# A change to a kernel

A Trainium2 kernel in raw Bass. Each change is traced through the code before it is run; then its result is given, and at the end why.

## The inputs

From the reference program:

~~~python
D_MODEL = 1024
BATCH = 1
SEQ = 256
DEPTH = 1
GDN_HEADS = 8
GDN_DK = 64
GDN_DV = 64
GDN_CONV = 4
GDN_CHUNK = 64
NSA_HEADS = 8
NSA_KV_GROUPS = 2
NSA_HPG = NSA_HEADS // NSA_KV_GROUPS
NSA_DH = 64
NSA_BRANCHES = 3
CMP_BLOCK = 32
CMP_STRIDE = 16
SEL_BLOCK = 64
N_SELECT = 16
WINDOW = 512
NSA_QBLOCK = 64
FORCE_BONUS = 1e4
REL_BUCKETS = 32
REL_MAX_DIST = 128
PEER_HEADS = 8
PEER_NKEYS = 128
PEER_N_EXPERTS = PEER_NKEYS * PEER_NKEYS
PEER_TOPK = 16
PEER_DQ = 256
PEER_DQH = PEER_DQ // 2
PEER_TOKBLOCK = 128
GDN_QKV_W = 2 * GDN_HEADS * GDN_DK + GDN_HEADS * GDN_DV
GDN_Z_W = GDN_HEADS * GDN_DV
GDN_BETA_W = GDN_HEADS
GDN_DECAY_W = GDN_HEADS
NSA_Q_W = NSA_HEADS * NSA_DH
NSA_KV_W = NSA_BRANCHES * 2 * NSA_KV_GROUPS * NSA_DH
NSA_GATE_W = NSA_HEADS * NSA_BRANCHES
MERGE_W = 2 * D_MODEL
N_IN = GDN_QKV_W + GDN_Z_W + GDN_BETA_W + GDN_DECAY_W + NSA_Q_W + NSA_KV_W + NSA_GATE_W + MERGE_W
RMS_EPS = 1e-6
NEG = -1e30
kernel_name = 'hybrid_gdn_nsa_peer_block'
def setup_inputs(seed: int = 0) -> dict:
    key = jax.random.key(seed)
    ks = jax.random.split(key, 24)
    f32 = jnp.float32
    def nrm(k, shape, sc):
        return jax.random.normal(k, shape, f32) * sc
    L = DEPTH
    dt = jnp.exp(jax.random.uniform(ks[5], (L, GDN_HEADS), f32, math.log(1e-3), math.log(1e-1)))
    return {
        'x': nrm(ks[0], (BATCH, SEQ, D_MODEL), 1.0),
        'rel_bias': nrm(ks[1], (REL_BUCKETS, NSA_HEADS), 0.5),
        'norm_final': 1.0 + nrm(ks[2], (D_MODEL,), 0.1),
        'norm_mix': 1.0 + nrm(ks[3], (L, D_MODEL), 0.1),
        'w_in': nrm(ks[4], (L, D_MODEL, N_IN), D_MODEL ** -0.5),
        'conv_w': nrm(ks[6], (L, GDN_CONV, GDN_QKV_W), GDN_CONV ** -0.5),
        'a_log': jnp.log(jax.random.uniform(ks[7], (L, GDN_HEADS), f32, 1.0, 16.0)),
        'dt_bias': dt + jnp.log(-jnp.expm1(-dt)),
        'gdn_norm': 1.0 + nrm(ks[8], (L, GDN_DV), 0.1),
        'cmp_pe_k': nrm(ks[9], (L, CMP_BLOCK, NSA_DH), 0.5),
        'cmp_pe_v': nrm(ks[10], (L, CMP_BLOCK, NSA_DH), 0.5),
        'cmp_w_k': nrm(ks[11], (L, CMP_BLOCK, NSA_DH, NSA_DH), (CMP_BLOCK * NSA_DH) ** -0.5),
        'cmp_w_v': nrm(ks[12], (L, CMP_BLOCK, NSA_DH, NSA_DH), (CMP_BLOCK * NSA_DH) ** -0.5),
        'w_branch_a': nrm(ks[13], (L, GDN_HEADS * GDN_DV, D_MODEL), (GDN_HEADS * GDN_DV) ** -0.5),
        'w_branch_b': nrm(ks[14], (L, NSA_HEADS * NSA_DH, D_MODEL), (NSA_HEADS * NSA_DH) ** -0.5),
        'w_out': nrm(ks[15], (L, D_MODEL, D_MODEL), D_MODEL ** -0.5),
        'norm_ffn': 1.0 + nrm(ks[16], (L, D_MODEL), 0.1),
        'w_query': nrm(ks[17], (L, D_MODEL, PEER_HEADS * PEER_DQ), D_MODEL ** -0.5),
        'sub_keys': nrm(ks[18], (L, PEER_HEADS, 2, PEER_NKEYS, PEER_DQH), PEER_DQH ** -0.5),
        'expert_u': nrm(ks[19], (L, PEER_N_EXPERTS, D_MODEL), D_MODEL ** -0.5),
        'expert_v': nrm(ks[20], (L, PEER_N_EXPERTS, D_MODEL), 0.5),
    }
def setup_inputs(seed=0):
    import zlib
    import numpy as np
    out = dict(_drawn_inputs(seed))
    spreads = {}
    factors = {}
    for name, (base, spread) in spreads.items():
        noise = np.random.default_rng([zlib.crc32(name.encode()), seed]).standard_normal(out[name].shape)
        drawn = base * np.exp(spread * noise) if base else spread * noise
        out[name] = __import__('jax').numpy.asarray(drawn.astype(out[name].dtype))
    for name, factor in factors.items():
        out[name] = (out[name] * factor).astype(out[name].dtype)
    return out
~~~

## The kernel

This version passes the check below. Parts that the changes do not touch are left out, as marked.

~~~python
from contextlib import ExitStack
import concourse.bass as bass
from concourse import mybir
P = 128
T = 256
TT_ = T // P
D = 1024
KT = D // P
H = 8
HP = H // 2
DH = 64
CH = 64
# ... lines 13 to 15 left out
NCMP = (T - 32) // 16 + 1
EPS = 1e-6
NEG = -1e30
N_GDN, N_TOK, N_NSA, N_MERGE, N_CMP, N_AB, N_OUT, N_WQ, N_SK = 12, 8, 8, 16, 4, 8, 8, 16, 2
T_GDN = 0
T_TOK = T_GDN + N_GDN
T_NSA = T_TOK + N_TOK
T_MERGE = T_NSA + N_NSA
T_CMP = T_MERGE + N_MERGE
T_AB = T_CMP + N_CMP
# ... lines 26 to 33 left out
SPLIT = ([T_GDN + n for n in range(N_GDN)] + [T_NSA + n for n in range(N_NSA)]
         + [T_MERGE + n for n in range(N_MERGE)] + [T_WQ + n for n in range(N_WQ)])
M_U = len(SPLIT)
SPLIT = SPLIT + list(range(T_U, N_TILES))
C_ID, C_TRI, C_SAME, C_ONES, C_IOTA, C_LEV = 0, 128, 256, 384, 512, 640
# ... lines 39 to 48 stand in the diff
ALU = mybir.AluOpType
ACT = mybir.ActivationFunctionType
AX = mybir.AxisListType
def build(nc, x, stream, consts, params, onehot, relb, nfinal, bias_scratch, out, debug=None):
    ctx = ExitStack()
    with ctx:
        def sb(name, shape, dt=F32):
            return ctx.enter_context(nc.sbuf_tensor(name, shape, dt))
        semaphores = {}
        def sem(name):
            if name not in semaphores:
                semaphores[name] = ctx.enter_context(nc.semaphore(name))
            return semaphores[name]
        ring = sb("ring", [P, NSLOT, 1024])
        xr = sb("xr", [P, TT_, D])
        cst = sb("cst", [P, N_CONST])
        par = sb("par", [P, N_PAR])
        small = sb("small", [P, 640])
        arena = sb("arena", [P, 35200])
# ... lines 68 to 70 left out
        ps = ctx.enter_context(nc.psum_tensor("ps", [P, 8, 512], F32))
        def at(off, n):
            return arena[:, off:off + n]
        ident = cst[:, C_ID:C_ID + P]
        tri = cst[:, C_TRI:C_TRI + P]
        same = cst[:, C_SAME:C_SAME + P]
        ones = cst[:, C_ONES:C_ONES + P]
# ... lines 78 to 83 stand in the diff
        pad = at(2048, 12 * 259).rearrange("p (n t) -> p n t", n=12)
        conv = at(5160, 3072).rearrange("p (n t) -> p n t", n=12)
        kn, kb, qn, qd, kbg, vb = [
            at(2048 + 1024 * n, 1024).rearrange("p (i h d) -> p i h d", i=TT_, h=H) for n in range(6)]
        qkvt = at(8448, 3072).rearrange("p (i c) -> p i c", i=TT_)
        Tm = at(8448, 2048).rearrange("p (g h j) -> p g h j", g=4, h=HP)
        vn = at(8448, 512)
        S = at(8960, 512).rearrange("p (q e) -> p q e", q=HP)
        oaT = at(9472, 1024).rearrange("p (k t) -> p k t", k=HP)
        nsaf = at(11520, 2048).rearrange("p (n t) -> p n t", n=8)
        mg = at(13568, 4096).rearrange("p (n t) -> p n t", n=16)
        zs = at(17664, 1024).rearrange("p (i c) -> p i c", i=TT_)
        tk = at(18688, 592).rearrange("p (i c) -> p i c", i=TT_)
        BT = at(19328, 2048).rearrange("p (h j) -> p h j", h=H)
        BTrev = at(0, 2048).rearrange("p (h j) -> p h j", h=H)
        XT = at(21376, 4096).rearrange("p (x i q t) -> p x i q t", x=4, i=TT_, q=HP)
        onsa = at(21376, 1024).rearrange("p (i c) -> p i c", i=TT_)
# ... lines 101 to 103 left out
        DT = at(25472, 2048).rearrange("p (i h t) -> p i h t", i=TT_, h=H)
# ... lines 105 to 109 left out
        AbT = at(4096, 2048).rearrange("p (g h j) -> p g h j", g=4, h=HP)
        grhs = at(27520, 2048).rearrange("p (i h t) -> p i h t", i=TT_, h=H)
        kd = at(33664, 1024).rearrange("p (i h d) -> p i h d", i=TT_, h=H)
        kd_f = at(33664, 1024).rearrange("p (i c) -> p i c", i=TT_)
# ... lines 114 to 128 stand in the diff
        qT = at(16384, 4096).rearrange("p (n t) -> p n t", n=16)
# ... lines 130 to 153 left out
        sg = sm(8, 64).rearrange("p (i c) -> p i c", i=TT_)
        ga_ = sm(72, 16).rearrange("p (i h) -> p i h", i=TT_)
        gm = sm(88, 16).rearrange("p (i h) -> p i h", i=TT_)
        ge = sm(104, 16).rearrange("p (i h) -> p i h", i=TT_)
# ... lines 158 to 160 left out
        gg = sm(168, 16).rearrange("p (i h) -> p i h", i=TT_)
        ea = sm(184, 8)
        gcl = sm(192, 32).rearrange("p (i c) -> p i c", i=TT_)
        ngc = sm(224, 16).rearrange("p (i h) -> p i h", i=TT_)
        eg = sm(240, 16).rearrange("p (i h) -> p i h", i=TT_)
        neg_eg = sm(256, 16).rearrange("p (i h) -> p i h", i=TT_)
        ekd = sm(272, 16).rearrange("p (i h) -> p i h", i=TT_)
        egl = sm(288, 16).rearrange("p (i q c) -> p i q c", i=TT_, q=HP)
        ssq = sm(304, 32).rearrange("p (i c) -> p i c", i=TT_)
        rq = sm(336, 32).rearrange("p (i c) -> p i c", i=TT_)
# ... lines 171 to 178 left out
        rel = sm(576, 8)
        def par_cols(off, n):
            return par[:, off:off + n]
        def bank(b, a=0, n=512):
            return ps[:, b, a:a + n]
        def slot(n):
            return ring[:, n % NSLOT, :]
        def each(ap, n):
            return ap.unsqueeze(2).broadcast_to([ap.shape[0], ap.shape[1], n])
        def over(ap, n):
            return ap.unsqueeze(1).broadcast_to([ap.shape[0], n, ap.shape[1]])
# ... lines 190 to 195 left out
        def _(sp):
            sp.dma_start(xr[:, :, :], x.rearrange("(i p) d -> p i d", p=P)).then_inc(sem("x_in"), 16)
            sp.dma_start(cst[:, :], consts).then_inc(sem("consts_in"), 16)
            sp.dma_start(par[:, :], params).then_inc(sem("params_in"), 16)
            sp.dma_start(E[0:33, :], onehot).then_inc(sem("onehot_in"), 16)
            sp.dma_start(rel[0:33, :], relb).then_inc(sem("onehot_in"), 16)
            def load(n):
                sp.dma_start(slot(n), stream[n]).then_inc(sem(f"slot{n % NSLOT}_in"), 16)
            for n in range(T_U + NSLOT):
                if n >= NSLOT:
                    old = n - NSLOT
                    if old in SPLIT:
                        sp.wait_ge(sem("lo_ready"), 2 * SPLIT.index(old) + 2)
# ... lines 209 to 214 stand in the diff
                    sp.wait_ge(sem("lo_ready"), turn * (2 * NSLOT) + 2 * (M_U + s + 1))
                    sp.dma_start(slot(n), stream[turn * NSLOT + n]).then_inc(sem(f"slot{n % NSLOT}_in"), 16)
            sp.wait_ge(sem("out_ready"), TT_)
            sp.dma_start(out.rearrange("(i p) d -> p i d", p=P), xr[:, :, :]).then_inc(sem("stored"), 16)
            sp.wait_ge(sem("stored"), 16)
        @block.tensor
        def _(pe):
            def mm(o, lhsT, rhs, start=True, stop=True):
                return pe.matmul(o, lhsT, rhs, start=start, stop=stop, skip_group_check=True)
            def arrived(n):
                pe.wait_ge(sem(f"slot{n % NSLOT}_in"), 16 * (n // NSLOT + 1))
            pe.wait_ge(sem("consts_in"), 16)
# ... lines 227 to 241 left out
                    m.then_inc(sem("tiles_used" if half else "half_used"), 1)
            def project(n, tile):
                if n >= 4:
                    pe.wait_ge(sem("proj_evac"), n - 3)
                by_h(n % 4, SPLIT.index(tile))
# ... lines 247 to 249 left out
            for k in range(N_TOK):
# ... lines 251 to 256 left out
                m.then_inc(sem("tiles_used"), 1)
            for n in range(N_NSA):
                project(N_GDN + n, T_NSA + n)
            for f in range(6):
                part, i = f // 2, f % 2
                pe.wait_ge(sem("silu_done"), 4 * (part + 1))
                pe.wait_ge(*[(sem("z_evac"), 1), (sem("tok_evac"), 1), (sem("z_evac"), 2), (sem("tok_evac"), 2),
                             (sem("tt_evac"), 1), (sem("tt_evac"), 2)][f])
# ... lines 265 to 360 stand in the diff
                    m = mm(bank(n % 2, b * nk, nk), nsaf[rows, h % 4, i * P:(i + 1) * P],
                           nsaf[rows, 5 + b, 0:nk], start=(b == 0))
                m.then_inc(sem("s_done"), 1)
# ... lines 364 to 372 stand in the diff
                m.then_inc(sem("pT_done"), 1)
            def nsa_values(n):
# ... lines 375 to 380 stand in the diff
                               tk[:, j, 40 + 128 * b + DH * g:][:, 0:DH], start=(h == 0 and j == 0), stop=(j == i))
# ... lines 382 to 476 left out
                m.then_inc(sem("tiles_used"), 1)
# ... lines 478 to 484 left out
                m.then_inc(sem("tiles_used"), 1)
# ... lines 486 to 511 left out
                        m.then_inc(sem("tiles_used" if f % 4 == 3 else "key_sc_done"), 1)
# ... lines 513 to 534 left out
                    m.then_inc(sem("tiles_used" if half else "half_used"), 1)
# ... lines 536 to 571 left out
        def _(act):
            def tile_done(n):
                act.wait_ge(sem("tiles_used"), n + 1)
            def split(ms, past=0):
                n = SPLIT[ms]
                for half in range(2):
                    cols = slice(512 * half, 512 * half + 512)
                    act.wait_ge(sem(f"slot{n % NSLOT}_in"), past * (16 // NSLOT) + 16 * (n // NSLOT + 1))
                    if ms >= 2:
                        if half == 0:
                            act.wait_ge(sem("half_used"), past + (ms - 1))
                        else:
                            act.wait_ge(sem("tiles_used"), past + (SPLIT[ms - 2] + 1))
                    act.activation(wsplit[:, ms % 2, 0, cols], slot(n)[:, cols], ACT.Copy)\
                       .then_inc(sem("hi_ready"), 1)
            def split_h(turn):
                for f in range(4):
                    i, half = f // 2, f % 2
                    act.wait_ge(sem("hT_ready"), 4 * turn + f + 1)
# ... lines 591 to 599 stand in the diff
            for n in range(N_GDN + 2):
                if n < N_GDN:
                    tile_done(T_GDN + n)
                    act.activation(pad[:, n, 3:259], bank(n % 4, 0, T), ACT.Copy).then_inc(sem("proj_evac"), 1)
# ... lines 604 to 610 left out
            tile_done(T_TOK + N_TOK - 1)
            for i in range(TT_):
                act.activation(zs[:, i, :], bank(4 + 2 * i), ACT.Silu).then_inc(sem("z_evac"), 1)
            for n in range(N_NSA):
# ... lines 615 to 624 stand in the diff
                tile_done(T_MERGE + n)
                act.activation(mg[:, n, :], bank((N_GDN + N_NSA + n) % 4, 0, T), ACT.Sigmoid)\
# ... lines 627 to 664 stand in the diff
                    nk = P * (i + 1)
                    act.wait_ge(sem("s_ready"), n + 1)
                    for b in range(2):
                        m = act.activation(Sb[:, n % 2, b * nk:(b + 1) * nk], Sb[:, n % 2, b * nk:(b + 1) * nk], ACT.Exp,
# ... lines 669 to 690 left out
            for c in range(T // CH):
                rows = slice(CH * (c % 2), CH * (c % 2) + CH)
# ... lines 693 to 724 left out
                act.wait_ge(sem("tiles_used"), group * GROUP + (T_U + first + s + 1))
# ... lines 726 to 753 left out
                act.wait_ge(sem("tiles_used"), group * GROUP + (T_V + s))
# ... lines 755 to 774 left out
            act.wait_ge(sem("tiles_used"), N_TILES)
# ... lines 776 to 780 left out
        def _(dve):
            chain = [0]
            def link(m):
                chain[0] += 1
                m.then_inc(sem("dve_chain"), 1)
                dve.wait_ge(sem("dve_chain"), chain[0])
            tt, ts, stt = dve.tensor_tensor, dve.tensor_scalar, dve.scalar_tensor_tensor
            def tile_done(n):
                dve.wait_ge(sem("tiles_used"), n + 1)
# ... lines 790 to 806 left out
            def split_h(turn):
                for f in range(4):
# ... lines 809 to 811 left out
                    tt(hsplit[:, 1, part[0], part[1]], hT[:, part[0], part[1]],
                       hsplit[:, 0, part[0], part[1]].bitcast(F32), ALU.subtract).then_inc(sem("hT_split"), 1)
            split_h(0)
            for n in range(N_GDN):
                dve.wait_ge(sem("proj_evac"), n + 1)
# ... lines 817 to 827 left out
            dve.wait_ge(sem("tok_evac"), TT_)
# ... lines 829 to 845 stand in the diff
            link(tt(gz, ge, gr, ALU.mult))
            link(tt(gt, gz, gz, ALU.mult))
            link(ts(gp, gt, 1.0 / 17, None, ALU.mult))
            for k in range(15, 1, -2):
                link(stt(out=gp, in0=gp, scalar=1.0 / k, in1=gt, op0=ALU.add, op1=ALU.mult))
# ... lines 851 to 856 stand in the diff
            dve.wait_ge(sem("tt_done"), 6)
            dve.wait_ge(sem("sg_ready"), 1)
            def heads(i, part):
                return qkvt[:, i, 512 * part:512 * part + 512].rearrange("p (h d) -> p h d", h=H)
# ... lines 861 to 898 stand in the diff
                tt(kbg[:, i], kb[:, i], each(neg_eg[:, i, :], DH), ALU.mult)
                link(tt(kd[:, i], kn[:, i], each(ekd[:, i, :], DH), ALU.mult))
            for i in range(TT_):
                dve.wait_ge(sem("DT_exp"), i + 1)
                link(tt(DT[:, i], DT[:, i], over(tri, H), ALU.mult))
            for r in range(8):
                which, i, p = r // 4, (r // 2) % 2, r % 2
                dve.wait_ge(sem("am_done"), r + 1)
# ... lines 907 to 926 stand in the diff
            for i in range(TT_):
                dve.wait_ge(sem("pc_exp"), i + 1)
                link(dve.tensor_reduce(sums[:, i, :, 0], pc[:, i, :, 0:NCMP], AX.X, ALU.add))
                tt(pc[:, i], pc[:, i], over(cmask[:, i, :], H), ALU.mult).then_inc(sem("pc_ready"), 1)
            def branch_gates(i, b0, b1):
                gates = sg[:, i, 8:32].rearrange("p (h b) -> p h b", h=H)
                link(dve.reciprocal(coef[:, i, :, b0:b1], sums[:, i, :, b0:b1]))
                link(tt(coef[:, i, :, b0:b1], coef[:, i, :, b0:b1], gates[:, :, b0:b1], ALU.mult))
# ... lines 935 to 943 stand in the diff
                dve.wait_ge(sem("s_done"), n + 1)
# ... lines 945 to 947 left out
                stt(out=s, in0=bank(n % 2, 0, 2 * nk).rearrange("p (b j) -> p b j", b=2), scalar=DH ** -0.5,
                    in1=over(BT[:, h, T - nk:T], 2), op0=ALU.mult, op1=ALU.add).then_inc(sem("s_evac"), 1)
                dve.wait_ge(sem("s_evac"), n + 1)
                dve.tensor_reduce(mx[:, n, :], s, AX.X, ALU.max, negate=True).then_inc(sem("s_ready"), 1)
            dve.wait_ge(sem("pT_done"), TT_ * H)
            dve.wait_ge(sem("pv_done"), TT_ * H)
            for i in range(TT_):
# ... lines 955 to 960 left out
                tt(onsa[:, i, :], onsa[:, i, :], Sb[:, 1, :], ALU.add).then_inc(sem("onsa_ready"), 1)
# ... lines 962 to 967 left out
            for c in range(T // CH):
                rows = slice(CH * (c % 2), CH * (c % 2) + CH)
# ... lines 970 to 1128 left out
        def _(pool):
            def rest(ms, past=0):
                for half in range(2):
                    cols = slice(512 * half, 512 * half + 512)
                    pool.wait_ge(sem("hi_ready"), past * 2 + (2 * ms + half + 1))
                    pool.tensor_tensor(wsplit[:, ms % 2, 1, cols], slot(SPLIT[ms])[:, cols],
                                       wsplit[:, ms % 2, 0, cols].bitcast(F32), ALU.subtract)\
# ... lines 1136 to 1166 stand in the diff
                    .then_inc(sem("TT0_part"), 1)
                pool.wait_ge(sem("TT0_part"), g + 1)
                pool.tensor_tensor(TT[:, g], over(ident, HP), TT[:, g], ALU.subtract).then_inc(sem("TT0_ready"), 1)
# ... lines 1170 to 1189 left out
def _constants():
# ... lines 1191 to 1201 left out
    c[:, C_FLIP:C_FLIP + P] = (k + i) == P - 1
# ... lines 1203 to 1221 stand in the diff
    w_in = a["w_in"][0]
    stream = np.zeros((N_TILES, P, 1024), np.float32)
    def by_columns(w, cols, first):
# ... lines 1225 to 1250 left out
    par = np.zeros((P, N_PAR), np.float32)
# ... lines 1252 to 1272 left out
    scratch = nc.dram_tensor("bias_scratch", (H, N_E1), F32, kind="Internal").ap()
    build(nc, bias_scratch=scratch, out=out, **aps)
    r = run_bass_kernel_spmd(nc, [{"in_" + k: np.ascontiguousarray(v) for k, v in arrays.items()}], core_ids=[0])
    return r.results[0]["out"].reshape(1, T, D)
~~~

## The check

Each version is built for the chip and then run in the instruction-level simulator with its race detector on. The run must end, and the outputs must be finite and agree with the reference within bounds. A version can fail by a data race, a semaphore race, a deadlock, NaN or inf, wrong values, a read of memory that it has not written, or a refusal by the build. The simulator fills memory that was never written with NaN and refuses most reads of bytes that still belong to an earlier tile.

## Change 1, to the kernel above

~~~diff
--- before.py
+++ after.py
@@ -39,10 +39,12 @@
 N_LEV = 6
 C_CMASK = C_LEV + N_LEV * 128
 C_FLIP = C_CMASK + 32
-N_CONST = C_FLIP + 128
+C_HEAD = C_FLIP + 128
+C_GROUP = C_HEAD + H
+N_CONST = C_GROUP + P
 R_NM, R_NF, R_CW, R_PE, R_ALOG, R_DT, R_GN = 0, 8, 16, 64, 128, 136, 144
 N_PAR = 208
-N_E1, N_E2 = 384, 511
+N_E1 = 384
 F32 = mybir.dt.float32
 F32R = mybir.dt.float32r
 U32 = mybir.dt.uint32
@@ -78,6 +80,8 @@
         iota = cst[:, C_IOTA:C_IOTA + P]
         level = cst[:, C_LEV:C_LEV + N_LEV * P].rearrange("p (l j) -> p l j", l=N_LEV)
         flip = cst[:, C_FLIP:C_FLIP + P]
+        head_of = cst[:, C_HEAD:C_HEAD + H]
+        group_rows = cst[:, C_GROUP:C_GROUP + P]
         cmask = cst[:, C_CMASK:C_CMASK + 32].rearrange("p (i n) -> p i n", i=TT_)
         hT = at(0, 2048).rearrange("p (k t) -> p k t", k=KT)
         Yb = at(0, 2048).rearrange("p (g h j) -> p g h j", g=4, h=HP)
@@ -114,15 +118,15 @@
         Sb = at(3072, 1024).rearrange("p (b j) -> p b j", b=2)
         PT = at(26496, 1024).rearrange("p (b j) -> p b j", b=2)
         vcbd = at(10496, 512)
-        kcmpT = at(11008, 16)
-        vcs = at(11024, 128)
-        bcmp = at(34688, 256).rearrange("p (i h n) -> p i h n", i=TT_, h=H)
+        kcmpT = at(11008, 32)
+        vcs = at(11040, DH)
+        kc2 = at(8448, P)
         pc = at(34944, 256).rearrange("p (i h n) -> p i h n", i=TT_, h=H)
         pc_f = at(34944, 256).rearrange("p (i c) -> p i c", i=TT_)
         pcT = at(11152, 256).rearrange("p (i t) -> p i t", i=TT_)
-        rrs = at(32600, 384)
-        E = at(25472, N_E1 + N_E2)
-        kcpe = at(31616, 960).rearrange("p (s l n) -> p s l n", s=2, l=32)
+        rrs = at(26400, 384)
+        E = at(25472, N_E1)
+        kcbd = at(31616, 2048).rearrange("p (s l g n) -> p s l g n", s=2, l=32, g=2)
         junk = at(27520, 2048).rearrange("p (i c) -> p i c", i=TT_)
         sq = at(29568, 2048).rearrange("p (i c) -> p i c", i=TT_)
         act_w = at(0, NKEYS * T).rearrange("p (e t) -> p e t", e=NKEYS)
@@ -209,6 +213,14 @@
                     else:
                         sp.wait_ge(sem("tiles_used"), old + 1)
                 load(n)
+                if n == T_MERGE + 4:
+                    sp.wait_ge(sem("bias_read"), 1)
+                    sp.dma_start(bias_scratch, rrs[0:H, :]).then_inc(sem("bias_row_out"), 16)
+                if n == T_CMP + 3:
+                    sp.wait_ge(sem("bias_row_out"), 16)
+                    sp.wait_ge(sem("tiles_used"), T_CMP)
+                    sp.dma_start(BTrev, bass.AP(bias_scratch.tensor, 0, [[1, P], [N_E1, H], [1, T]]))\
+                        .then_inc(sem("BTrev_in"), 16)
             with sp.Fori(0, (N_TILES - T_U) // NSLOT - 1, 1) as turn:
                 for s in range(NSLOT):
                     n = T_U + NSLOT + s
@@ -265,96 +277,101 @@
                 for j in range(4):
                     m = pe.transpose(bank(4 + f % 4, j * P, P), conv[:, part * 4 + j, i * P:(i + 1) * P], ident)
                 m.then_inc(sem("tt_done"), 1)
-            project(N_GDN + N_NSA, T_MERGE)
-            pe.wait_ge(sem("onehot_in"), 32)
-            pe.wait_ge(sem("tt_evac"), 6)
-            mm(bank(4, 0, N_E1)[0:H], rel[0:33, :], E[0:33, 0:N_E1]).then_inc(sem("bias_row_done"), 1)
-            for i in range(TT_):
-                for n in range(NCMP):
-                    k = N_E1 + 224 - 16 * n + P * i
-                    m = mm(bank(5, (i * NCMP + n) * H, H), E[0:33, k:k + P], rel[0:33, :],
-                           start=(i == 0 and n == 0))
-            m.then_inc(sem("bias_cmp_done"), 1)
-            for n in range(1, N_MERGE):
-                project(N_GDN + N_NSA + n, T_MERGE + n)
-            pe.wait_ge(sem("g_ready"), 1)
-            pe.wait_ge(sem("bias_read"), 3)
-            for i in range(TT_):
-                mm(bank(4, 16 * i, 8), tri, gg[:, i, :], start=(i == 0))
-                m = mm(bank(4, 16 * i + 8, 8), same, gg[:, i, :], start=False)
-            m.then_inc(sem("gcl_done"), 1)
-            for i in range(TT_):
+            def bias_row():
+                pe.wait_ge(sem("onehot_in"), 32)
+                pe.wait_ge(sem("tt_evac"), 6)
+                mm(bank(7, 0, N_E1)[0:H], rel[0:33, :], E[0:33, 0:N_E1]).then_inc(sem("bias_row_done"), 1)
+            def decay_sums():
+                pe.wait_ge(sem("g_ready"), 1)
+                for i in range(TT_):
+                    mm(bank(4, 16 * i, 8), tri, gg[:, i, :], start=(i == 0))
+                    m = mm(bank(4, 16 * i + 8, 8), same, gg[:, i, :], start=False)
+                m.then_inc(sem("gcl_done"), 1)
+            def decay_rows(i):
                 pe.wait_ge(sem("grhs_ready"), i + 1)
                 for half in range(2):
-                    if i == 1 and half == 1:
-                        pe.wait_ge(sem("gcl_evac"), 1)
+                    if i == 1:
+                        pe.wait_ge(*((sem("gcl_evac"), 1) if half else (sem("bias_read"), 1)))
                     m = mm(bank(4 + (1 + 2 * i + half) % 4), ones, grhs[:, i, 4 * half:4 * half + 4, :])
                 m.then_inc(sem("gbc_done"), 1)
+            def rows_back(first):
+                for f in range(first, first + 4):
+                    which, i = f // 2, f % 2
+                    pe.wait_ge(sem("gdn_rows_ready"), f + 1)
+                    if f >= 4:
+                        pe.wait_ge(sem("fT_evac"), f - 3)
+                    else:
+                        pe.wait_ge(sem("gbc_read"), 2)
+                    src = at(2048 + 1024 * which, 1024).rearrange("p (i c) -> p i c", i=TT_)
+                    for q in range(HP):
+                        m = pe.transpose(bank(4 + f % 4, q * P, P), src[:, i, q * P:(q + 1) * P], ident)
+                    m.then_inc(sem("fT_done"), 1)
+            def chunk_products(which):
+                pe.wait_ge(sem("fT_evac"), 8)
+                for r in range(4 * which, 4 * which + 4):
+                    i, p = (r // 2) % 2, r % 2
+                    if r >= 4:
+                        pe.wait_ge(sem("am_evac"), r - 3)
+                    rows = slice(DH * p, DH * p + DH)
+                    for q in range(HP):
+                        m = mm(bank(4 + r % 4, q * P, P), XT[rows, 0, i, q, :], XT[rows, 1 + which, i, q, :],
+                               start=(q == 0))
+                    m.then_inc(sem("am_done"), 1)
+            for n in range(N_MERGE):
+                project(N_GDN + N_NSA + n, T_MERGE + n)
+                if n == 0:
+                    bias_row()
+                elif n == 1:
+                    decay_sums()
+                elif n == 2:
+                    decay_rows(0)
+                elif n == 3:
+                    decay_rows(1)
+                elif n == 8:
+                    rows_back(0)
+                elif n == 10:
+                    rows_back(4)
+                elif n == 12:
+                    chunk_products(0)
+            chunk_products(1)
             pe.wait_ge(sem("proj_evac"), N_GDN + N_NSA + N_MERGE)
-            for f in range(8):
-                which, i = f // 2, f % 2
-                pe.wait_ge(sem("gdn_rows_ready"), f + 1)
-                if f >= 4:
-                    pe.wait_ge(sem("fT_evac"), f - 3)
-                src = at(2048 + 1024 * which, 1024).rearrange("p (i c) -> p i c", i=TT_)
-                for q in range(HP):
-                    m = pe.transpose(bank(f % 4, q * P, P), src[:, i, q * P:(q + 1) * P], ident)
-                m.then_inc(sem("fT_done"), 1)
-            pe.wait_ge(sem("gbc_read"), 2)
-            pe.wait_ge(sem("DT_in"), 2)
-            pe.wait_ge(sem("fT_evac"), 8)
-            for r in range(8):
-                which, i, p = r // 4, (r // 2) % 2, r % 2
-                if r >= 4:
-                    pe.wait_ge(sem("am_evac"), r - 3)
-                rows = slice(DH * p, DH * p + DH)
-                for q in range(HP):
-                    m = mm(bank(4 + r % 4, q * P, P), XT[rows, 0, i, q, :], XT[rows, 1 + which, i, q, :],
-                           start=(q == 0))
-                m.then_inc(sem("am_done"), 1)
-            pe.wait_ge(sem("kcpe_ready"), 4)
+            pe.wait_ge(sem("kcbd_ready"), 8)
             for s in range(2):
                 for half in range(2):
                     tile = T_CMP + 2 * s + half
                     arrived(tile)
                     w = slot(tile).rearrange("p (l e) -> p l e", l=16)
-                    for g in range(2):
-                        rows = slice(DH * g, DH * g + DH)
-                        for l in range(16):
-                            ll = half * 16 + l
-                            if s == 0:
-                                m = mm(ps[rows, g, 0:NCMP], w[rows, l, :], kcpe[rows, 0, ll, :],
-                                       start=(ll == 0), stop=(ll == 31))
-                            else:
-                                m = mm(ps[0:NCMP, 2 + g, 0:DH], kcpe[rows, 1, ll, :], w[rows, l, :],
-                                       start=(ll == 0), stop=(ll == 31))
+                    for l in range(16):
+                        ll = half * 16 + l
+                        m = mm(bank(s, 0, DH)[0:32], kcbd[:, s, ll, :, :], w[:, l, :], start=(ll == 0), stop=(ll == 31))
                     m.then_inc(sem("tiles_used"), 1)
-            pe.wait_ge(sem("kvcmp_evac"), 4)
+            pe.wait_ge(sem("kc_ready"), 1)
+            pe.transpose(bank(2, 0, 32), kc2[0:32, :], ident[0:32, 0:32]).then_inc(sem("kcT_done"), 1)
+            pe.wait_ge(sem("vc_ready"), 1)
+            mm(bank(3, 0, DH), group_rows[0:32, :], vcs[0:32, :]).then_inc(sem("vc_copied"), 1)
+            pe.wait_ge(sem("BTrev_in"), 16)
             pe.wait_ge(sem("am_evac"), 8)
+            for b in range(4):
+                mm(bank(4 + b), flip, BTrev[:, 2 * b:2 * b + 2, :]).then_inc(sem("BT_done"), 1)
+            pe.wait_ge(sem("kvcmp_evac"), 2)
             for i in range(TT_):
                 for g in range(2):
                     rows = slice(DH * g, DH * g + DH)
                     for q in range(4):
-                        m = mm(bank(4 + 2 * i + g, q * 16, NCMP), nsaf[rows, q, i * P:(i + 1) * P],
-                               kcmpT[rows, 0:NCMP], start=(q == 0))
+                        m = mm(bank(2 * i + g, q * 16, NCMP), nsaf[rows, q, i * P:(i + 1) * P],
+                               kcmpT[rows, 16 * g:16 * g + NCMP], start=(q == 0))
                     m.then_inc(sem("sc_done"), 1)
-            pe.wait_ge(sem("BTrev_in"), 16)
-            for b in range(4):
-                mm(bank(b), flip, BTrev[:, 2 * b:2 * b + 2, :]).then_inc(sem("BT_done"), 1)
             pe.wait_ge(sem("BT_in"), 4)
-            pe.wait_ge(sem("vcbd_in"), 16 * H)
             for i in range(TT_):
                 pe.wait_ge(sem("pc_ready"), i + 1)
-                pe.transpose(bank(i, 0, P), pc_f[:, i, :], ident).then_inc(sem("pcT_done"), 1)
+                pe.transpose(bank(4 + i, 0, P), pc_f[:, i, :], ident).then_inc(sem("pcT_done"), 1)
             for i in range(TT_):
                 pe.wait_ge(sem("pcT_evac"), i + 1)
-                mm(bank(2 + i), pcT[:, i, :], vcbd).then_inc(sem("oc_done"), 1)
+                mm(bank(6 + i), pcT[:, i, :], vcbd).then_inc(sem("oc_done"), 1)
             def nsa_scores(n):
                 i, h = n // H, n % H
                 nk = P * (i + 1)
-                if n < 2:
-                    pe.wait_ge(sem("pcT_evac"), n + 1)
-                else:
+                if n >= 2:
                     pe.wait_ge(sem("s_evac"), n - 1)
                 rows = slice(DH * (h // 4), DH * (h // 4) + DH)
                 for b in range(2):
@@ -364,9 +381,7 @@
             def nsa_transpose(n):
                 i = n // H
                 pe.wait_ge(sem("p_ready"), n + 1)
-                if n < 2:
-                    pe.wait_ge(sem("oc_evac"), n + 1)
-                else:
+                if n >= 2:
                     pe.wait_ge(sem("pT_evac"), n - 1)
                 for j in range(2 * (i + 1)):
                     m = pe.transpose(bank(2 + n % 2, j * P, P), Sb[:, n % 2, j * P:(j + 1) * P], ident)
@@ -375,6 +390,8 @@
                 i, h = n // H, n % H
                 g = h // 4
                 pe.wait_ge(sem("pT_evac"), n + 1)
+                if n == H:
+                    pe.wait_ge(sem("oc_evac"), TT_)
                 for b in range(2):
                     for j in range(i + 1):
                         m = mm(bank(4 + 2 * i + b, h * DH, DH), PT[:, n % 2, (b * (i + 1) + j) * P:][:, 0:P],
@@ -591,9 +608,9 @@
                     part = slice(4 * half, 4 * half + 4), slice(i * P, (i + 1) * P)
                     act.activation(hsplit[:, 0, part[0], part[1]], hT[:, part[0], part[1]], ACT.Copy)\
                        .then_inc(sem("hT_hi"), 1)
-            split(0)
             act.wait_ge(sem("rms_mean"), 1)
             act.activation(rms[:, 4:6], rms[:, 2:4], ACT.Sqrt).then_inc(sem("rms_root"), 1)
+            split(0)
             split(1)
             split_h(0)
             act.wait_ge(sem("pad_zero"), 1)
@@ -615,10 +632,16 @@
                 tile_done(T_NSA + n)
                 act.activation(nsaf[:, n, :], bank((N_GDN + n) % 4, 0, T), ACT.Copy).then_inc(sem("proj_evac"), 1)
                 split(N_GDN + n + 2)
+                if n == 1:
+                    act.wait_ge(sem("ge_in"), 1)
+                    act.activation(ge, ge, ACT.Exp).then_inc(sem("ge_out"), 1)
+                    act.activation(ea, par_cols(R_ALOG, 8), ACT.Exp).then_inc(sem("ge_out"), 1)
             for f in range(6):
                 act.wait_ge(sem("tt_done"), f + 1)
                 act.activation(qkvt[:, f % 2, 512 * (f // 2):][:, 0:512], bank(4 + f % 4), ACT.Copy)\
                    .then_inc(sem("tt_evac"), 1)
+            act.wait_ge(sem("ssq_ready"), 1)
+            act.activation(rq, ssq, ACT.Sqrt).then_inc(sem("rq_root"), 1)
             act.wait_ge(sem("tok_evac"), TT_)
             act.activation(sg, tk[:, :, 0:32], ACT.Sigmoid).then_inc(sem("sg_ready"), 1)
             for n in range(N_MERGE):
@@ -627,38 +650,35 @@
                    .then_inc(sem("proj_evac"), 1)
                 if n + 2 < N_MERGE:
                     split(N_GDN + N_NSA + n + 2)
-                if n == 3:
-                    act.wait_ge(sem("ge_in"), 1)
-                    act.activation(ge, ge, ACT.Exp).then_inc(sem("ge_out"), 1)
-                    act.activation(ea, par_cols(R_ALOG, 8), ACT.Exp).then_inc(sem("ge_out"), 1)
-                    act.wait_ge(sem("ssq_ready"), 1)
-                    act.activation(rq, ssq, ACT.Sqrt).then_inc(sem("rq_root"), 1)
-            act.wait_ge(sem("gcl_evac"), 1)
-            act.activation(eg, gcl[:, :, 0:8], ACT.Exp).then_inc(sem("eg_ready"), 1)
-            act.wait_ge(sem("ekd_in"), 1)
-            act.activation(ekd, ekd, ACT.Exp).then_inc(sem("ekd_ready"), 1)
-            for i in range(TT_):
-                act.wait_ge(sem("DT_in"), i + 1)
-                for p in range(2):
-                    rows = slice(DH * p, DH * p + DH)
-                    for half in range(2):
-                        b = 4 + (1 + 2 * i + half) % 4
-                        src = ps[rows, b, :].rearrange("p (q z c t) -> p q z c t", q=2, z=2, c=2)[:, :, p, :, CH - 1]
-                        m = act.activation(egl[rows, i, 2 * half:2 * half + 2, :], src, ACT.Exp)
-                m.then_inc(sem("gbc_read"), 1)
-                act.activation(DT[:, i], DT[:, i], ACT.Exp).then_inc(sem("DT_exp"), 1)
-            for f in range(8):
-                act.wait_ge(sem("fT_done"), f + 1)
-                act.activation(XT[:, f // 2, f % 2], bank(f % 4), ACT.Copy).then_inc(sem("fT_evac"), 1)
+                if n == 5:
+                    act.wait_ge(sem("gcl_evac"), 1)
+                    act.activation(eg, gcl[:, :, 0:8], ACT.Exp).then_inc(sem("eg_ready"), 1)
+                    act.wait_ge(sem("ekd_in"), 1)
+                    act.activation(ekd, ekd, ACT.Exp).then_inc(sem("ekd_ready"), 1)
+                    for i in range(TT_):
+                        act.wait_ge(sem("DT_in"), i + 1)
+                        for p in range(2):
+                            rows = slice(DH * p, DH * p + DH)
+                            for half in range(2):
+                                b = 4 + (1 + 2 * i + half) % 4
+                                src = ps[rows, b, :].rearrange("p (q z c t) -> p q z c t", q=2, z=2, c=2)
+                                m = act.activation(egl[rows, i, 2 * half:2 * half + 2, :], src[:, :, p, :, CH - 1],
+                                                   ACT.Exp)
+                        m.then_inc(sem("gbc_read"), 1)
+                        act.activation(DT[:, i], DT[:, i], ACT.Exp).then_inc(sem("DT_exp"), 1)
+                if n in (9, 11):
+                    for f in range(2 * (n - 9), 2 * (n - 9) + 4):
+                        act.wait_ge(sem("fT_done"), f + 1)
+                        act.activation(XT[:, f // 2, f % 2], bank(4 + f % 4), ACT.Copy).then_inc(sem("fT_evac"), 1)
+            for b in range(4):
+                act.wait_ge(sem("BT_done"), b + 1)
+                act.activation(BT[:, 2 * b:2 * b + 2, :], bank(4 + b), ACT.Copy).then_inc(sem("BT_in"), 1)
             for i in range(TT_):
                 act.wait_ge(sem("pc_in"), i + 1)
                 act.activation(pc[:, i], pc[:, i], ACT.Exp).then_inc(sem("pc_exp"), 1)
-            for b in range(4):
-                act.wait_ge(sem("BT_done"), b + 1)
-                act.activation(BT[:, 2 * b:2 * b + 2, :], bank(b), ACT.Copy).then_inc(sem("BT_in"), 1)
             for i in range(TT_):
                 act.wait_ge(sem("pcT_done"), i + 1)
-                act.activation(pcT[:, i, :], bank(i, 0, P), ACT.Copy).then_inc(sem("pcT_evac"), 1)
+                act.activation(pcT[:, i, :], bank(4 + i, 0, P), ACT.Copy).then_inc(sem("pcT_evac"), 1)
             for n in range(TT_ * H + 1):
                 if n < TT_ * H:
                     i, h = n // H, n % H
@@ -829,17 +849,6 @@
             link(tt(gs, tk[:, :, 32:40], over(par_cols(R_DT, 8), TT_), ALU.add))
             link(ts(gm, gs, 0.0, None, ALU.max))
             stt(out=ge, in0=gs, scalar=-1.0, in1=gs, op0=ALU.mult, op1=ALU.min).then_inc(sem("ge_in"), 1)
-            for s in range(2):
-                dve.wait_ge(sem("proj_evac"), N_GDN + (8 if s else 5))
-                src = nsaf[:, 7 if s else 4, :].rearrange("p (m b) -> p b m", b=16)
-                for a in range(2):
-                    tt(kcpe[:, s, 16 * a:16 * a + 16, :], src[:, :, a:a + NCMP],
-                       each(par_cols(R_PE + 32 * s + 16 * a, 16), NCMP), ALU.add).then_inc(sem("kcpe_ready"), 1)
-            dve.wait_ge(sem("tt_evac"), 4)
-            for i in range(TT_):
-                link(tt(sq[:, i, :], qkvt[:, i, 0:1024], qkvt[:, i, 0:1024], ALU.mult))
-                link(dve.tensor_reduce(ssq[:, i, :], sq[:, i, :].rearrange("p (h d) -> p h d", d=DH), AX.X, ALU.add))
-            ts(ssq, ssq, EPS, None, ALU.add).then_inc(sem("ssq_ready"), 1)
             dve.wait_ge(sem("ge_out"), 2)
             link(ts(gz, ge, 2.0, None, ALU.add))
             link(dve.reciprocal(gr, gz))
@@ -851,6 +860,32 @@
             link(stt(out=gp, in0=gp, scalar=1.0, in1=gz, op0=ALU.add, op1=ALU.mult))
             link(stt(out=gp, in0=gp, scalar=2.0, in1=gm, op0=ALU.mult, op1=ALU.add))
             stt(out=gg, in0=gp, scalar=-1.0, in1=over(ea, TT_), op0=ALU.mult, op1=ALU.mult).then_inc(sem("g_ready"), 1)
+            dve.wait_ge(sem("g_ready"), 1)
+            dve.wait_ge(sem("consts_in"), 16)
+            for i in range(TT_):
+                tt(grhs[:, i], over(tri, H), each(gg[:, i, :], P), ALU.mult).then_inc(sem("grhs_ready"), 1)
+            dve.wait_ge(sem("nsa_zero"), 2)
+            for s in range(2):
+                dve.wait_ge(sem("proj_evac"), N_GDN + (8 if s else 5))
+                for g in range(2):
+                    rows = slice(DH * g, DH * g + DH)
+                    src = nsaf[rows, 7 if s else 4, :].rearrange("p (m b) -> p b m", b=16)
+                    for a in range(2):
+                        pe_cols = par[rows, R_PE + 32 * s + 16 * a:R_PE + 32 * s + 16 * a + 16]
+                        tt(kcbd[rows, s, 16 * a:16 * a + 16, g, 0:NCMP], src[:, :, a:a + NCMP],
+                           each(pe_cols, NCMP), ALU.add).then_inc(sem("kcbd_ready"), 1)
+            dve.wait_ge(sem("tt_evac"), 4)
+            for i in range(TT_):
+                link(tt(sq[:, i, :], qkvt[:, i, 0:1024], qkvt[:, i, 0:1024], ALU.mult))
+                link(dve.tensor_reduce(ssq[:, i, :], sq[:, i, :].rearrange("p (h d) -> p h d", d=DH), AX.X, ALU.add))
+            ts(ssq, ssq, EPS, None, ALU.add).then_inc(sem("ssq_ready"), 1)
+            dve.wait_ge(sem("bias_row_done"), 1)
+            dve.tensor_copy(rrs[0:H, :], bank(7, 0, N_E1)[0:H]).then_inc(sem("bias_read"), 1)
+            dve.wait_ge(sem("gcl_done"), 1)
+            dve.tensor_copy(gcl, bank(4, 0, 32).rearrange("p (i c) -> p i c", i=TT_)).then_inc(sem("gcl_evac"), 1)
+            dve.wait_ge(sem("gcl_evac"), 1)
+            tt(ekd, gcl[:, :, 8:16], gcl[:, :, 0:8], ALU.subtract).then_inc(sem("ekd_in"), 1)
+            link(ts(ngc, gcl[:, :, 0:8], -1.0, None, ALU.mult))
             dve.wait_ge(sem("rq_root"), 1)
             link(dve.reciprocal(rq, rq))
             link(ts(rq[:, :, 0:8], rq[:, :, 0:8], DH ** -0.5, None, ALU.mult))
@@ -861,38 +896,28 @@
             for i in range(TT_):
                 tt(kn[:, i], heads(i, 1), each(rq[:, i, 8:16], DH), ALU.mult).then_inc(sem("gdn_rows_ready"), 1)
             dve.wait_ge(sem("gdn_rows_ready"), 2)
-            for i in range(TT_):
-                tt(kb[:, i], kn[:, i], each(sg[:, i, 0:8], DH), ALU.mult).then_inc(sem("gdn_rows_ready"), 1)
-            for i in range(TT_):
-                tt(qn[:, i], heads(i, 0), each(rq[:, i, 0:8], DH), ALU.mult).then_inc(sem("gdn_rows_ready"), 1)
-            dve.wait_ge(sem("tt_evac"), 6)
-            for i in range(TT_):
-                link(tt(vb[:, i], heads(i, 2), each(sg[:, i, 0:8], DH), ALU.mult))
-            for i in range(TT_):
-                z = zs[:, i, :].rearrange("p (h d) -> p h d", h=H)
-                dve.wait_ge(sem("z_evac"), i + 1)
-                link(tt(z, z, over(par_cols(R_GN, DH), H), ALU.mult))
-            dve.wait_ge(sem("bias_row_done"), 1)
-            dve.tensor_copy(rrs[0:H, :], bank(4, 0, N_E1)[0:H]).then_inc(sem("bias_read"), 1)
-            dve.wait_ge(sem("bias_cmp_done"), 1)
-            for i in range(TT_):
-                src = bank(5, i * NCMP * H, NCMP * H).rearrange("p (n h) -> p h n", h=H)
-                dve.tensor_copy(bcmp[:, i, :, 0:NCMP], src).then_inc(sem("bias_read"), 1)
-            dve.wait_ge(sem("gcl_done"), 1)
-            dve.tensor_copy(gcl, bank(4, 0, 32).rearrange("p (i c) -> p i c", i=TT_)).then_inc(sem("gcl_evac"), 1)
-            dve.wait_ge(sem("gcl_evac"), 1)
-            tt(ekd, gcl[:, :, 8:16], gcl[:, :, 0:8], ALU.subtract).then_inc(sem("ekd_in"), 1)
-            link(ts(ngc, gcl[:, :, 0:8], -1.0, None, ALU.mult))
-            dve.wait_ge(sem("eg_ready"), 1)
-            dve.wait_ge(sem("gdn_rows_ready"), 6)
-            for i in range(TT_):
-                tt(qd[:, i], qn[:, i], each(eg[:, i, :], DH), ALU.mult).then_inc(sem("gdn_rows_ready"), 1)
+            dve.wait_ge(sem("bias_row_out"), 16)
             for i in range(TT_):
                 dve.wait_ge(sem("gbc_done"), i + 1)
                 for h in range(H):
                     m = stt(out=DT[:, i, h, :], in0=bank(4 + (1 + 2 * i + h // 4) % 4, (h % 4) * P, P),
                             scalar=ngc[:, i, h:h + 1], in1=tri, op0=ALU.add, op1=ALU.mult)
                 m.then_inc(sem("DT_in"), 1)
+            for i in range(TT_):
+                tt(kb[:, i], kn[:, i], each(sg[:, i, 0:8], DH), ALU.mult).then_inc(sem("gdn_rows_ready"), 1)
+            for i in range(TT_):
+                tt(qn[:, i], heads(i, 0), each(rq[:, i, 0:8], DH), ALU.mult).then_inc(sem("gdn_rows_ready"), 1)
+            dve.wait_ge(sem("tt_evac"), 6)
+            for i in range(TT_):
+                link(tt(vb[:, i], heads(i, 2), each(sg[:, i, 0:8], DH), ALU.mult))
+            for i in range(TT_):
+                z = zs[:, i, :].rearrange("p (h d) -> p h d", h=H)
+                dve.wait_ge(sem("z_evac"), i + 1)
+                link(tt(z, z, over(par_cols(R_GN, DH), H), ALU.mult))
+            dve.wait_ge(sem("eg_ready"), 1)
+            dve.wait_ge(sem("gdn_rows_ready"), 6)
+            for i in range(TT_):
+                tt(qd[:, i], qn[:, i], each(eg[:, i, :], DH), ALU.mult).then_inc(sem("gdn_rows_ready"), 1)
             link(ts(neg_eg, eg, -1.0, None, ALU.mult))
             dve.wait_ge(sem("ekd_ready"), 1)
             for i in range(TT_):
@@ -907,20 +932,27 @@
                 dst = attnT if which else AT
                 tt(dst[:, i, p:H:2, :], bank(4 + r % 4).rearrange("p (q t) -> p q t", q=HP), DT[:, i, p:H:2, :],
                    ALU.mult).then_inc(sem("am_evac"), 1)
-            for g in range(2):
-                rows = slice(DH * g, DH * g + DH)
-                tile_done(T_CMP + 1)
-                dve.tensor_copy(kcmpT[rows, 0:NCMP], ps[rows, g, 0:NCMP]).then_inc(sem("kvcmp_evac"), 1)
-            for g in range(2):
-                tile_done(T_CMP + 3)
-                dve.tensor_copy(vcs[0:NCMP, g * DH:(g + 1) * DH], ps[0:NCMP, 2 + g, 0:DH]).then_inc(sem("kvcmp_evac"), 1)
-            dve.wait_ge(sem("nsa_zero"), 1)
+            tile_done(T_CMP + 1)
+            tt(kc2[0:32, :].rearrange("p (g d) -> p g d", g=2), over(bank(0, 0, DH)[0:32], 2),
+               each(head_of[0:32, 0:2], DH), ALU.mult).then_inc(sem("kc_ready"), 1)
+            tile_done(T_CMP + 3)
+            dve.tensor_copy(vcs[0:32, :], bank(1, 0, DH)[0:32]).then_inc(sem("vc_ready"), 1)
+            dve.wait_ge(sem("kcT_done"), 1)
+            dve.tensor_copy(kcmpT, bank(2, 0, 32)).then_inc(sem("kvcmp_evac"), 1)
+            dve.wait_ge(sem("vc_copied"), 1)
+            tt(vcbd.rearrange("p (h d) -> p h d", h=H), over(bank(3, 0, DH), H), each(head_of, DH), ALU.mult)\
+                .then_inc(sem("kvcmp_evac"), 1)
+            seen = [(P - 32) // 16 + 1, NCMP]
+            link(dve.memset(pc[:, 0, :, seen[0]:NCMP], NEG))
+            dve.wait_ge(sem("BT_in"), 4)
             for i in range(TT_):
                 for g in range(2):
                     dve.wait_ge(sem("sc_done"), 2 * i + g + 1)
-                    link(stt(out=pc[:, i, 4 * g:4 * g + 4, 0:NCMP],
-                             in0=bank(4 + 2 * i + g, 0, 64).rearrange("p (q n) -> p q n", q=4)[:, :, 0:NCMP],
-                             scalar=DH ** -0.5, in1=bcmp[:, i, 4 * g:4 * g + 4, 0:NCMP], op0=ALU.mult, op1=ALU.add))
+                    j0 = (TT_ - 1 - i) * P + 31
+                    link(stt(out=pc[:, i, 4 * g:4 * g + 4, 0:seen[i]],
+                             in0=bank(2 * i + g, 0, 64).rearrange("p (q n) -> p q n", q=4)[:, :, 0:seen[i]],
+                             scalar=DH ** -0.5, in1=BT[:, 4 * g:4 * g + 4, j0:j0 + 16 * seen[i] - 15:16],
+                             op0=ALU.mult, op1=ALU.add))
                 link(dve.tensor_reduce(cmx[:, i, :], pc[:, i, :, 0:NCMP], AX.X, ALU.max))
                 tt(pc[:, i, :, 0:NCMP], pc[:, i, :, 0:NCMP], each(cmx[:, i, :], NCMP), ALU.subtract)\
                     .then_inc(sem("pc_in"), 1)
@@ -935,9 +967,8 @@
             for i in range(TT_):
                 branch_gates(i, 0, 1)
                 dve.wait_ge(sem("oc_done"), i + 1)
-                tt(onsa[:, i, :].rearrange("p (h d) -> p h d", h=H), bank(2 + i).rearrange("p (h d) -> p h d", h=H),
+                tt(onsa[:, i, :].rearrange("p (h d) -> p h d", h=H), bank(6 + i).rearrange("p (h d) -> p h d", h=H),
                    each(coef[:, i, :, 0], DH), ALU.mult).then_inc(sem("oc_evac"), 1)
-            dve.wait_ge(sem("BT_in"), 4)
             for n in range(TT_ * H):
                 i, h = n // H, n % H
                 nk = P * (i + 1)
@@ -1136,31 +1167,13 @@
                         .then_inc(sem("lo_ready"), 1)
             pool.memset(pad[:, :, 0:3], 0.0).then_inc(sem("pad_zero"), 1)
             pool.memset(pc, 0.0).then_inc(sem("nsa_zero"), 1)
+            pool.memset(kcbd, 0.0).then_inc(sem("nsa_zero"), 1)
             rest(0)
             rest(1)
             for ms in range(2, N_GDN + N_NSA + N_MERGE):
                 rest(ms)
-            pool.wait_ge(sem("consts_in"), 16)
-            pool.wait_ge(sem("g_ready"), 1)
-            for i in range(TT_):
-                for h in range(H):
-                    m = pool.tensor_scalar(grhs[:, i, h, :], tri, gg[:, i, h:h + 1], None, ALU.mult)
-                m.then_inc(sem("grhs_ready"), 1)
-            pool.wait_ge(sem("bias_read"), 1)
-            pool.dma_start(bias_scratch, rrs[0:H, :]).then_inc(sem("bias_row_out"), 16)
-            pool.wait_ge(sem("bias_row_out"), 16)
-            pool.wait_ge(sem("tiles_used"), T_CMP)
-            pool.dma_start(BTrev, bass.AP(bias_scratch.tensor, 0, [[1, P], [N_E1, H], [1, T]]))\
-                .then_inc(sem("BTrev_in"), 16)
-            pool.wait_ge(sem("gcl_evac"), 1)
-            pool.memset(vcbd, 0.0).then_inc(sem("vcbd_zero"), 1)
-            pool.wait_ge(sem("vcbd_zero"), 1)
-            pool.wait_ge(sem("kvcmp_evac"), 4)
-            for h in range(H):
-                g = h // 4
-                pool.dma_start(vcbd[16 * h:16 * h + NCMP, h * DH:(h + 1) * DH], vcs[0:NCMP, g * DH:(g + 1) * DH])\
-                    .then_inc(sem("vcbd_in"), 16)
             pool.wait_ge(sem("am_evac"), 4)
+            pool.wait_ge(sem("tiles_used"), T_AB)
             for g in range(4):
                 i, p = g // 2, g % 2
                 pool.tensor_tensor(TT[:, g], AT[:, i, p:H:2, :], over(level[:, 0, :], HP), ALU.mult)\
@@ -1203,19 +1216,18 @@
     for lv in range(N_LEV):
         b = 1 << lv
         c[:, C_LEV + lv * P:C_LEV + (lv + 1) * P] = (k // (2 * b) == i // (2 * b)) & ((i // b) % 2 == 1) & ((k // b) % 2 == 0)
+    c[:, C_HEAD:C_HEAD + H] = (k // 16) == np.arange(H)[None, :]
+    c[:, C_GROUP:C_GROUP + P] = (k // 16 == i // 64) & (k % 16 == i % 16)
     for t in range(TT_):
         for n in range(NCMP):
             c[:, C_CMASK + 16 * t + n] = (16 * n + 31) <= (np.arange(P) + P * t)
     def bucket(d):
         far = 16 + int(np.float32(np.log(np.float32(max(d, 1) / 16))) / np.float32(math.log(8.0)) * np.float32(16))
         return d if d < 16 else min(far, 31)
-    e = np.zeros((33, N_E1 + N_E2), np.float32)
+    e = np.zeros((33, N_E1), np.float32)
     for m in range(N_E1):
         d = T - 1 - m
         e[bucket(d) if d >= 0 else 32, m] = 1.0
-    for m in range(N_E2):
-        d = m - (T - 1)
-        e[bucket(d) if d >= 0 else 32, N_E1 + m] = 1.0
     return c, e
 def _layout(a):
     import numpy as np
~~~

### Trace

1. Hunks in order.
- Constants: `C_HEAD` (8 columns) and `C_GROUP` (128) appended to `cst`; `N_E2` dropped.
- Views: `head_of`, `group_rows` added; `kcmpT` 32 wide at 11008, `vcs` 64 at 11040, `kc2` 128 at 8448, `rrs` at 26400, `E` 384 at 25472, `kcbd` 2048 at 31616; `bcmp` removed.
- SP: both bias DMAs move here from Pool.
- PE: bias row in bank 7; decay, transposes and chunk products in banks 4-7 interleaved with merge projections; new compression products, banks 0-3; flip in 4-7, pc transposes 4-5, oc 6-7; start waits trimmed.
- ACT: `split(0)` later, `ge`/`ea` Exp at NSA trip 1, decay at merge trip 5, `XT` copies at trips 9 and 11, BT before pc.
- DVE: `grhs` now here, `kcbd`, reordered DT/kb/qn, kc2/vcs/vcbd, strided BT bias.
- Pool: second memset; DMAs removed; wait for `T_AB`.
- Host: two constants, shorter one-hot.

2. Space: `cst` grows 136*4 = 544 bytes. Lines 68-70 and `NSLOT` are not printed, so no total can be formed; the growth is small.

3. E, rrs and DT. E is 25472..25856, rrs 26400..26784, DT 25472..27520, so DT overwrites both. Does DT come too early? DVE waits `bias_row_done` (E read by PE), copies rrs, and before the DT loop has `dve.wait_ge(sem("bias_row_out"), 16)`. The full 16 means that the DMA landed, so rrs has been read. Closed.

4. SP order. After `load(32)` it waits `bias_read` 1. DVE reaches that after `proj_evac` 20, `tt_evac` 4, `nsa_zero` 2 and `bias_row_done`. PE gives `bias_row_done` after merge tile 28, already loaded. ACT gives `tt_evac` before it waits `ssq_ready`, and DVE issues ssq before its bias wait. No cycle. After `load(47)` SP waits `bias_row_out` 16 and `tiles_used` 44, with compression tiles 44-47 already issued. The second DMA reads DRAM after the first DMA's full count, and overwrites hT only once all merge tiles are used.

5. ACT at NSA trip 1 waits `ge_in`. DVE produces it after `tok_evac`, with no NSA wait in the printed lines. `ea` reads par; DVE's par read precedes `ge_in`, which orders the load. `tok_evac`'s producer is left out, but ACT waited for it elsewhere and PE used it before its transposes. No cycle is visible.

6. Banks 4-7 during merges. tt transposes use 4,5,6,7,4,5; `bias_row` waits `tt_evac` 6 and writes 7. Decay sums write 4. `decay_rows(0)` writes 5,6; `decay_rows(1)` writes 7 after `bias_read` 1, then 4 after `gcl_evac` 1. `rows_back(0)` waits `gbc_read` 2, which ACT raises after `DT_in` 2, so both readers are finished. f=4..7 wait `fT_evac` 1..4. `chunk_products(0)` waits `fT_evac` 8; r=4..7 wait `am_evac` 1..4. Clean.

7. Cycle test. ACT trip 5 needs merge tile 5, `gcl_evac`, `ekd_in`, `DT_in` 2; DVE needs `rq_root` (before merges), `bias_row_out` (SP, step 4) and `gbc_done` 2, which PE gives after merge 3. PE at `rows_back(0)` follows merge 8 and needs kb, rows 3 and 4, which need nothing later. `rows_back(4)` follows merge 10 and needs `fT_evac` 4 from ACT trip 9, whose tile 9 is done, and qd, which needs `eg_ready` from trip 5. ACT trip 11 needs tile 11, projected after `rows_back(4)`. PE's first chunk products follow tile 12. No circular wait.

8. XT now lands at 21376..25472 while projections still run. Does a projection operand live there? `hsplit` is declared in left-out lines. It and `wsplit` are both read with `.bitcast(F32)`, which fits tensors of another dtype outside the F32 arena, but the declaration is not printed. No printed view read by the merges overlaps XT. This stays a residual risk.

9. `grhs` on DVE: `wait_ge(g_ready,1)` and `consts_in` precede; [128,8,128] against two broadcasts. PE waits `grhs_ready` i+1. Legal.

10. `kcbd`: Pool memsets it, DVE waits `nsa_zero` 2, then writes [64,16,15] per s, g, a: 8 increments, matching PE's wait of 8. Inputs and output of g=1 all start at partition 64. sq ends at 31616 and kd starts at 33664. Column 15 and the other group's rows stay 0.

11. Products: lhsT is [128, 2x16], giving M=32, rhs [128,64], output 32x64 in bank s, start at ll=0 and stop at ll=31 over two tiles. Rows 64g+d carry the same weights, as the old per-group read required. Old projections in banks 0-3 are drained by `proj_evac` 36. kc2 multiplies by `head_of[0:32,0:2]`: rows 0-15 keep g=0, rows 16-31 g=1. Transposed it gives [(g d),(g n)], read as `16 * g:16 * g + NCMP` on rows of g. Right.

12. `group_rows`: output row 16h+n takes vcs row 16*(h//4)+n, since i//64 = h//4. Then `head_of` masks to the diagonal block, equal to the eight removed DMAs. Every row is written. DVE's two-input reads have one PSUM operand each. `kc_ready`, `kcT_done`, `vc_ready`, `vc_copied` alternate PE and DVE without a cycle.

13. Bias by stride. BT[t,h,j] means distance 128+t-j. The wanted distance is 128i+t-16n-31, so j = 128(1-i)+31+16n, which is j0. i=0: start 159, 7 entries, last 255. i=1: start 31, 15 entries, last 255; stop is 256 both times. Is seen[0]=7 enough? 16n+31 <= 127 gives n <= 6. The other 8 columns get NEG. For t<31 all 15 entries equal NEG and sum 15, as formerly, and cmask zeroes them. DVE waits `BT_in` 4; the memset and each `stt` are linked.

14. BT chain: PE flips wait `BTrev_in` and `am_evac` 8, before the `kvcmp_evac` 2 wait; ACT copies before it waits `pc_in`. DVE's `BT_in` wait can therefore be met. pc transposes in 4,5 and oc in 6,7 follow `BT_in` 4.

15. Trimmed waits. Scores n=0,1 write banks 0,1 and transposes write 2,3: DVE has read all four score banks before `pc_ready` 2, which PE waited for. Values i=0 write banks 4,5 after `pcT_evac` 2; i=1 writes 6,7 after `oc_evac` 2 at n==8. Covered.

16. Pool. `consts_in` is no longer waited directly; `am_evac` 4 comes from DVE after its own `consts_in`. TT's address is left out; if it shares 31616, `tiles_used` T_AB = 48 means that every kcbd read is complete. Nothing before `tiles_used` 48 needs TT.

17. Start flags: scores use start at q=0, which clears the bank across the written quadrants, the stale compression bits included, as the Trainium skill's PSUM page says. Later q use disjoint columns and overwrite.

18. Weighing: no fault appears in printed lines. The riskiest new access is DT over E and rrs, closed by `dve.wait_ge(sem("bias_row_out"), 16)`; the unseen residue is the placement of `hsplit` against the early XT writes and the memset of 32984..33664. The forecast is a pass.

Verdict before the run: it passes the check (chance of passing: 80 in 100).

### Result

The version passed the check.

## Why change 1 passed

A near version failed with a data race:

~~~text
RaceCondition: Single-core race (core 0)
WRITE(arena) without proper synchronization with prior op READ(arena) that updates bias_row_out to 16, but this WRITE only waited on bias_row_out >= 0. The prior op is SDMA packets on HWDGE queue of SP (qSPDynamicHW) engines 0,1,2,3,4,5,6,7 (#40 on engine 0).
Prior Instruction I-124 :  SP DMACopy wait:S[bias_read]>=1 out=[dt.float32@bias_scratch_set:[[384, 8], [1, 384]]] in=[dt.float32@arena_set+26400:[[35200, 8], [1, 384]]] queue=qSPDynamicHW mode=Copy oob_is_err=True cce_op=AluOpType.bypass single_packet=False ant_dge_precooked=True  update:S[bias_row_out]+=16
[cut]
~~~

From that version to this one:

~~~diff
--- before.py
+++ after.py
@@ -214,5 +214,5 @@
                         sp.wait_ge(sem("tiles_used"), old + 1)
                 load(n)
-                if n == T_MERGE + 6:
+                if n == T_MERGE + 4:
                     sp.wait_ge(sem("bias_read"), 1)
                     sp.dma_start(bias_scratch, rrs[0:H, :]).then_inc(sem("bias_row_out"), 16)
@@ -897,4 +897,5 @@
                 tt(kn[:, i], heads(i, 1), each(rq[:, i, 8:16], DH), ALU.mult).then_inc(sem("gdn_rows_ready"), 1)
             dve.wait_ge(sem("gdn_rows_ready"), 2)
+            dve.wait_ge(sem("bias_row_out"), 16)
             for i in range(TT_):
                 dve.wait_ge(sem("gbc_done"), i + 1)
~~~

The easiest place to break is the new home of `rrs`: floats 26400 to 26784 of `arena`, inside `DT` (25472 to 27520). SP's DMA to `bias_scratch` reads `rrs` on its own queue, while DVE's `DT` loop writes the same bytes. `bias_read` orders only DVE's copy before the DMA. The DMA's read is ordered before the `DT` writes by `dve.wait_ge(sem("bias_row_out"), 16)`. By the Trainium skill's DMA page only the full 16 means that all the data has landed, so the source has been read by then.

The near version lacked that wait. Its message names I-124, which reads `arena_set+26400`, and an arena write that "only waited on bias_row_out >= 0". The write is cut off; it is likely DVE's first `DT` write that meets `rrs`: `i` = 0, `h` = 7, floats 26368 to 26496. The near diff also issues the DMA two loads earlier, which by itself orders nothing against DVE. No run separates the two edits.

Before the change `rrs` lay at 32600 to 32984, outside `DT`, so the `DT` writes needed no such wait. The rule, that a DMA's source may be overwritten after its full completion count, comes from the message and the skill page.

The wait closes no cycle: SP's DMA needs `bias_read`, which DVE raises before it. The DMA also stands behind load 32 in SP's order, whose slot wait depends on the unprinted `NSLOT`; the pass shows that it is met.

The trace in hindsight. Step 3 decided it: it found `DT` over both `E` and `rrs` and closed the pair with the wait that the near version lacks. Step 4 then checked that the DMA it waits for can be issued. Recounted: `T_MERGE` 28, so the row DMA follows load 32; `T_CMP` 44 and the read-back follows load 47.

Steps 2, 5, 8 and 16 rest in part on left-out lines: `NSLOT`, the producer of `tok_evac`, the place of `hsplit`, the address of `TT`. The pass settles space, and shows that in the simulator neither the early `XT` writes nor the early memset raced or spoiled a value. What a chip does was not run.

To carry over. When a change moves a DMA's source into bytes that a compute engine writes later, find the wait for the DMA's full completion count that stands before its first overlapping write, that engine's own or that of another engine whose later increment it has waited for, then check that the DMA can be issued without that engine's later work.
